# A change to a kernel

A Trainium2 kernel in raw Bass. Each change is traced through the code before it is run; then its result is given, and at the end why.

## The inputs

From the reference program:

~~~python
D_MODEL = 1024
BATCH = 1
SEQ = 256
DEPTH = 1
D_MIX = D_MODEL
ATT_HEADS = 8
ATT_HEAD_DIM = 64
ATT_WIDTH = ATT_HEADS * ATT_HEAD_DIM
DILATED_PATTERNS = ((128, 1), (512, 4), (2048, 16))
Q_BLOCK = 128
ROPE_THETA = 10000.0
GLA_HEADS = 4
GLA_KEY_DIM = 64
GLA_VAL_DIM = 128
GLA_KEY_WIDTH = GLA_HEADS * GLA_KEY_DIM
GLA_VAL_WIDTH = GLA_HEADS * GLA_VAL_DIM
GLA_GATE_RANK = 16
GLA_GATE_NORMALIZER = 16.0
GLA_CHUNK = 64
IN_SPLITS = (ATT_WIDTH, ATT_WIDTH, ATT_WIDTH, GLA_KEY_WIDTH, GLA_KEY_WIDTH,
             GLA_VAL_WIDTH, GLA_VAL_WIDTH, GLA_GATE_RANK)
D_IN = sum(IN_SPLITS)
N_EXPERTS = 32
TOP_K = 4
D_FF = D_MODEL
SWIGLU_LIMIT = 7.0
SWIGLU_ALPHA = 1.702
MOE_BLOCK = 128
NORM_EPS = 1e-6
N_MOD = 6
DN_HEADS = 4
DN_HEAD_DIM = 128
DN_WIDTH = DN_HEADS * DN_HEAD_DIM
DN_CONV = 4
DN_CHUNK = 64
MB_HEADS = 8
MB_HEAD_DIM = 64
MB_WIDTH = MB_HEADS * MB_HEAD_DIM
MB_BLOCK = 256
MB_TOPK = 3
MB_QCHUNK = 32
N_BRANCH = 2
DEPTH_3 = 2
CHUNK = 64
HGRN_BLOCK = 16
A_DK = 128
def setup_inputs(seed=0):
    out = dict(first_inputs(seed))
    for name, value in second_inputs(seed + 1).items():
        if name != "x":
            out[name + "_2"] = value
    for name, value in third_inputs(seed + 2).items():
        if name != "x":
            out[name + "_3"] = value
    return out
def setup_inputs(seed=0):
    import zlib
    import numpy as np
    out = dict(_drawn_inputs(seed))
    spreads = {}
    factors = {'b_gate': 2.745,
     'router_b': 2.98,
     'b_gate_up': 7.382,
     'b_down': 8.0,
     'g_post_ffn': 3.481,
     'g_pre_2': 5.869,
     'g_post_2': 8.0,
     'dn_norm_g_2': 8.0,
     'norm_mix_g_3': 6.987,
     'norm_ffn_g_3': 7.462,
     'hgrn_norm_g_3': 8.0,
     'odd_conv_b_3': 200.0,
     'odd_norm_g_3': 200.0,
     'ffn_conv_b_3': 8.0,
     'final_g_3': 21.263,
     'odd_conv_w_3': 3.844}
    for name, (base, spread) in spreads.items():
        noise = np.random.default_rng([zlib.crc32(name.encode()), seed]).standard_normal(out[name].shape)
        drawn = base * np.exp(spread * noise) if base else spread * noise
        out[name] = jnp.asarray(drawn.astype(out[name].dtype))
    for name, factor in factors.items():
        out[name] = (out[name] * factor).astype(out[name].dtype)
    return out
~~~

## The kernel

This version passes the check below. Parts that the changes do not touch are left out, as marked.

~~~python
from contextlib import ExitStack
import numpy as np
import concourse.bass as bass
from concourse import mybir
ALU = mybir.AluOpType
ACT = mybir.ActivationFunctionType
F32 = mybir.dt.float32
U32 = mybir.dt.uint32
I32 = mybir.dt.int32
AX = mybir.AxisListType
ADD, SUB, MUL, MAX, MIN = ALU.add, ALU.subtract, ALU.mult, ALU.max, ALU.min
D = 1024
# ... lines 13 to 17 left out
def const_table():
# ... lines 19 to 42 left out
    half = 32
# ... lines 44 to 52 left out
    at, cols, n = {}, [], 0
    for name, v in c.items():
        v = np.ascontiguousarray(v, dtype=np.float32)
        at[name] = (n, n + v.shape[1])
        n += v.shape[1]
        cols.append(v)
    return at, np.concatenate(cols, axis=1)
# ... lines 60 to 86 left out
class Tally:
    def __init__(self, sem, at):
        self.sem, self.at, self.n = sem, at, 0
# ... lines 90 to 97 left out
    def name(self, *key):
        self.at.made[key] = (self.sem, self.n)
    def leave(self, *key):
        left = self.at.gone.setdefault(key, [])
        if (self.sem, self.n) not in left:
            left.append((self.sem, self.n))
class Banks:
    def __init__(self, ps, at, lo=0, hi=8):
        self.ps, self.at, self.lo, self.n, self.k = ps, at, lo, hi - lo, 0
        self.user, self.held = [()] * (hi - lo), set()
    def take(self, e, *key, hold=False):
        while self.k % self.n in self.held:
            self.k += 1
        i = self.k % self.n
        self.k += 1
        due = {}
        for user in self.user[i]:
            for sem, n in self.at.leavers(*user):
                due[sem.name] = max(due.get(sem.name, (0, sem)), (n, sem), key=lambda d: d[0])
        for n, sem in due.values():
            e.wait_ge(sem, n)
        self.user[i] = (("bank",) + key,)
        self.at.made[("bank", self.at.variant) + key] = self.lo + i
        if hold:
            self.held.add(i)
        return self.ps[:, self.lo + i, :]
    def drop(self, *key):
        self.held.discard(self.at.made[("bank", self.at.variant) + key] - self.lo)
    def __call__(self, *key):
        return self.ps[:, self.at.number("bank", self.at.variant, *key), :]
class Ring:
    def __init__(self, slots, sems, at, n):
        self.slots, self.sems, self.at, self.k, self.turn = slots, sems, at, 0, list(range(n))
# ... lines 131 to 152 left out
    def load(self, e, src, rows, n, *key):
        self.fetch(e, src.rearrange("(k p) n -> p k n", p=128), rows // 128, *key)
    def tile(self, rows, n, *key):
        return self.slots[self.at.number("slot", *key)][:, 0:rows // 128 * n].rearrange("p (k n) -> p k n", n=n)
# ... lines 157 to 173 left out
def cols(i):
    return slice(i * 128, i * 128 + 128)
HC = [cols(i) for i in range(4)]
# ... lines 177 to 180 left out
def memory(nc, ctx):
    n = [0]
    def sb(name, shape, dt=F32, c=ctx):
        n[0] += 1
        return c.enter_context(nc.sbuf_tensor(f"{name}_{n[0]}", shape, dt))
# ... lines 186 to 201 left out
    m.st = sb("st", [128, 64])
    with ExitStack() as ph:
        f = m.first = Mem()
        f.XN, f.HT = sb("XN", [128, 2, D], c=ph), sb("HT", [128, 8, 256], c=ph)
        f.qT, f.kT = (sb(x, [128, 4, 256], c=ph) for x in ("qT", "kT"))
        f.va = sb("va", [128, 2, 512], c=ph)
        f.qg, f.kg = (sb(x, [128, 2, 256], c=ph) for x in ("qg", "kg"))
# ... lines 209 to 213 left out
        f.O = sb("O", [128, 2, D], c=ph)
# ... lines 215 to 223 left out
        f.XN, f.HT = sb("XN2", [128, 2, D], c=ph), sb("HT2", [128, 8, 256], c=ph)
# ... lines 225 to 235 left out
    with ExitStack() as ph:
        f = m.second = Mem()
        f.XN, f.HT = sb("XN3", [128, 2, D], c=ph), sb("HT3", [128, 8, 256], c=ph)
        f.O, f.zd = sb("O3", [128, 2, D], c=ph), sb("zd", [128, 2, 512], c=ph)
        f.CO, f.BG, f.AD = sb("CO", [128, 12, 256], c=ph), sb("BG", [128, 2, 8], c=ph), sb("AD", [128, 8], c=ph)
        f.zm, f.GC = sb("zm", [128, 2, 512], c=ph), sb("GC", [128, 2, 4, 4], c=ph)
# ... lines 242 to 247 left out
        with ExitStack() as pd:
            f.per = []
            for t in range(2):
                p = Mem()
                p.eR, p.aT, p.qk, p.U, p.T, p.Y, p.kg, p.vb = (
# ... lines 253 to 259 stand in the diff
        f.qa, f.ka, f.lf, f.bcu, f.qb, f.kb = (
            sb("e" + x, [128, 4, 256], c=ph) for x in ("qa", "ka", "lf", "bcu", "qb", "kb"))
        f.ia, f.ga, f.vb = (sb("e" + x, [128, 2, 512], c=ph) for x in ("ia", "ga", "vb"))
        f.SC = sb("SC", [128, 2, 512], c=ph)
        f.K1, f.Q1, f.KT, f.S0 = (sb("e" + x, [128, 512], c=ph) for x in ("K1", "Q1", "KT", "S0"))
        f.ZS, f.O = sb("ZS", [128, 4, 384], c=ph), sb("OE", [128, 2, 512], c=ph)
# ... lines 266 to 274 left out
        f.XN, f.HT = sb("XO3", [128, 2, D], c=ph), sb("HO3", [128, 8, 256], c=ph)
# ... lines 276 to 278 left out
        f.O, f.W, f.dn = sb("OO", [128, 2, D], c=ph), sb("WO", [128, 4, 384], c=ph), sb("dn", [128, 8], c=ph)
# ... lines 280 to 300 left out
def programs(T, out, m, ps, sems, slots, at_c, at):
    pe, act, dve, pool = (Tally(sems[x], at) for x in (
        "psum_ready", "scalar_written", "vector_written", "gpsimd_written"))
    bank = Banks(ps, at)
    ring = Ring(m.SLOTS, slots, at, 4)
    X, MOD, GR, AC2, st, CT, VT, CS, EPSC = m.X, m.MOD, m.GR, m.AC2, m.st, m.CT, m.VT, m.CS, m.EPSC
# ... lines 307 to 309 left out
    def V(name, j=0, k=1):
        return VT[:, VAT[name] + j:VAT[name] + j + k]
    ident, ones = C("ident"), C("ones")
# ... lines 313 to 316 left out
    def own(e, tally):
        if tally.n:
            e.wait_ge(*tally.now)
    def end(tally, who, stage):
        tally.name("end", stage, who)
    def join(e, stage):
        for who in ENGINES:
            sem, n = at("end", stage, who)
            if n:
                e.wait_ge(sem, n)
    def half(j, *key):
        return bank(*key, j - j % 2)[:, j % 2 * 256:j % 2 * 256 + 256]
    def vector_pieces(which):
        i = 0
        for name, r in VECS:
            a = T[name]
            axes = " ".join(f"a{i}" for i in range(len(a.shape)))
            src = a.rearrange(f"{axes} -> ({axes})").rearrange("(r q) -> r q", q=128)
# ... lines 335 to 359 left out
        for i, (dst, src, cleared) in enumerate(vector_pieces(0)):
# ... lines 361 to 388 left out
    def first_put_act(e, k):
        e.wait_ge(*at("first", "f", k))
        for j in range(k, k + 2):
            e.activation(m.first.HT[:, j, :], half(j, "first", "f"), ACT.Identity, bias=MOD[:, 0, j:j + 1],
                         scale=MOD[:, 1, j:j + 1]).then_inc(*act())
# ... lines 394 to 444 left out
        ada_acc_dve(e, 3, lo=256)
# ... lines 446 to 452 left out
        for dst, src, cleared in vector_pieces(1):
# ... lines 454 to 457 left out
    for l, (src, c0, ccol, kind, rest) in enumerate((
            (T["w_mod"][0], 0, 0, "cols", (VAT["b_mod"], VAT["g_pre_mix"], 0)),
            (T["w_mod"][0], 2048, 0, "row", (T["b_mod"][:, 2048:3072], T["g_post_mix"], 1)),
            (T["w_mod"][0], 3072, 0, "moe", (None, None, 1)),
            (T["w_mod"][0], 5120, 0, "row", (T["b_mod"][:, 5120:6144], T["g_post_ffn"], 0)),
            (T["w_ada_2"][0], 0, 8, "cols", (VAT["b_ada_2"], VAT["g_pre_2"], 2)),
# ... lines 464 to 474 left out
    def ada_load(e, n):
        ring.load(e, ADA[n][1][:, ADA[n][2]:ADA[n][2] + 512], 1024, 512, "ada", n)
# ... lines 477 to 486 left out
    ROW_BEFORE, ROWS_LANDED, before, landed = {}, {}, None, 0
# ... lines 488 to 501 left out
    def ada_acc_dve(e, n, ks=range(8), lo=0):
        _, _, _, ccol, _, _, _ = ADA[n]
        i = SIDE[n]
        w = ring.tile(1024, 512, "ada", n)
        if ks[0] == 0:
            e.wait_ge(*at("w", "ada", n))
            if n == 0:
                e.wait_ge(*at("cs"))
            if BEFORE[n] is not None:
                e.wait_ge(*at("ada summed", BEFORE[n]))
        for k in ks:
            acc = AC2[:, 2 * i + k % 2, lo:]
            c = CS[:, ccol + k:ccol + k + 1]
            if k < 2:
                e.tensor_scalar(acc, w[:, k, lo:], c, None, MUL).then_inc(*dve())
            else:
                own(e, dve)
                e.scalar_tensor_tensor(out=acc, in0=w[:, k, lo:], scalar=c, in1=acc, op0=MUL, op1=ADD).then_inc(*dve())
        if ks[-1] < 7:
            return
        dve.leave("w", "ada", n)
        own(e, dve)
        e.tensor_tensor(AC2[:, 2 * i, lo:], AC2[:, 2 * i, lo:], AC2[:, 2 * i + 1, lo:], ADD).then_inc(*dve("ada acc", n))
        if ADA[n][0] == "row":
            own(e, dve)
            e.wait_ge(sems["rows_landed"], ROWS_LANDED[n])
            j = ADA[n][4]
            e.tensor_tensor(AC2[0:1, 2 * i, :], AC2[0:1, 2 * i, :], m.ROW[0:1, 512 * j:512 * j + 512], ADD).then_inc(
                *dve("ada acc", n))
    def ada_sum_pe(e, n):
        kind, _, _, _, j, rest, _ = ADA[n]
        i = SIDE[n]
        b = bank.take(e, "ada", n)
        e.wait_ge(*at("ada acc", n))
        if kind == "cols":
            for f in range(4):
                ins = e.matmul(b[:, f:f + 1], AC2[:, 2 * i, cols(f)], ones[:, 0:1], start=True, stop=True,
                               skip_group_check=True)
        elif kind == "moe":
            rows = slice(64 * (j % 2), 64 * (j % 2) + 64)
            for k in range(8):
                ins = e.matmul(b[rows, k:k + 1], AC2[:, 2 * i, :].rearrange("q (p k) -> q k p", k=8)[:, k, :], ones[:, 0:1],
                               start=True, stop=True, skip_group_check=True)
        else:
            ins = e.matmul(b, ones, AC2[:, 2 * i, :], start=True, stop=True, skip_group_check=True)
        ins.then_inc(*pe("ada summed", n))
# ... lines 548 to 568 left out
    def ada_put_dve(e, n):
# ... lines 570 to 623 left out
    def ada_step_dve(e, n):
        if ADA[n][0] == "row" and ADA[n][4] == 0:
            ada_put_dve(e, n - 1)
            ada_acc_dve(e, n)
        else:
            ada_acc_dve(e, n)
            ada_put_dve(e, n - 1)
# ... lines 631 to 640 left out
    def turn_pe(e, tag, src, n):
        for k in range(0, n, 2):
            b = bank.take(e, tag, "f", k)
            for j in range(2):
                for t in range(2):
                    ins = e.transpose(b[:, j * 256 + t * 128:j * 256 + t * 128 + 128], src(t, k + j), ident)
            ins.then_inc(*pe(tag, "f", k))
    def turned_act(e, tag, dst, n, scale=None, shift=None):
        for k in range(0, n, 4):
            e.wait_ge(*at(tag, "f", k))
            b = bank(tag, "f", k)
            for j in range(2):
                o, i = dst[:, k + j, :], b[:, j * 256:j * 256 + 256]
                if scale is None or scale(k + j) is None:
                    e.activation(o, i, ACT.Copy).then_inc(*act())
                elif shift is None:
                    e.activation(o, i, ACT.Copy, scale=scale(k + j)).then_inc(*act())
                else:
                    e.activation(o, i, ACT.Identity, bias=shift(k + j), scale=scale(k + j)).then_inc(*act())
            act.leave("bank", tag, "f", k)
        act.name(tag, "act")
    def turned_dve(e, tag, dst, n, scale=None, shift=None):
        for k in range(2, n, 4):
            e.wait_ge(*at(tag, "f", k))
            b = bank(tag, "f", k)
            for j in range(2):
                o, i = dst[:, k + j, :], b[:, j * 256:j * 256 + 256]
                if scale is None or scale(k + j) is None:
                    e.tensor_copy(o, i).then_inc(*dve())
                elif shift is None:
                    e.tensor_scalar(o, i, scale(k + j), None, MUL).then_inc(*dve())
                else:
                    e.tensor_scalar(o, i, scale(k + j), shift(k + j), MUL, ADD).then_inc(*dve())
            dve.leave("bank", tag, "f", k)
        dve.name(tag, "dve")
    def features(e, tag):
        e.wait_ge(*at(tag, "act"))
        e.wait_ge(*at(tag, "dve"))
    def feat_pe(e, out_, w, c, n, HT):
        kc = w.shape[1]
        for k in range(kc):
            ins = e.matmul(out_, w[:, k, c:c + n], HT[:, k, :], start=k == 0, stop=k == kc - 1, skip_group_check=True)
        return ins
    def feats_pe(e, tag, wkey, w, n, HT):
        e.wait_ge(*at("w", *wkey))
        for j in range(0, n, 2):
            b = bank.take(e, tag, j)
            for i in range(2):
                ins = feat_pe(e, b[:, i * 256:i * 256 + 256], w, (j + i) * 128, 128, HT)
            ins.then_inc(*pe(tag, j))
        pe.leave("w", *wkey)
    def tok_pe(e, out_, w, c, n, HT, t, k0=0, start=True, stop=True):
# ... lines 693 to 715 left out
    def out_pe(e, tag, parts, OT, step=None, between=None):
        for hf in range(2):
# ... lines 718 to 739 left out
    def squares_act(e, base, t, hf, src, scratch, *to):
        e.activation(scratch, src, ACT.Square, accum_out=st[:, base + 2 * hf + t:base + 2 * hf + t + 1]).then_inc(
            *(act(to[0], "squares", t, hf) if to else act()))
        if hf == 0:
            own(e, act)
            e.activation(st[:, base + 4 + t:base + 5 + t], st[:, base + t:base + t + 1], ACT.Identity, bias=EPSC[:, :],
                         scale=1.0 / D).then_inc(*act())
# ... lines 747 to 751 left out
        for hf in range(2):
# ... lines 753 to 758 left out
        for hf in range(2):
# ... lines 760 to 765 left out
        for hf in range(2):
# ... lines 767 to 796 left out
        for hf, t in ((0, 0), (0, 1), (1, 0)):
# ... lines 798 to 822 left out
        for hf in range(2):
# ... lines 824 to 827 left out
        for hf, t in parts:
# ... lines 829 to 833 left out
        for hf in ((1,) if len(parts) == 3 else (0, 1)):
# ... lines 835 to 847 left out
        for hf, t in parts:
            post_part_act(e, o, scratch, hf, t)
        x_squares_act(e, f, tag, 0)
        for hf in ((1,) if len(parts) == 3 else (0, 1)):
# ... lines 852 to 903 left out
    def attention_dve(e, tag, f, mask, PT, O, step=None):
# ... lines 905 to 934 left out
    def headnorm_act(e, tag, src, nh, SQ, r):
        e.activation(SQ, src, ACT.Square).then_inc(*act(tag, "sq"))
        e.wait_ge(*at(tag, "sum"))
        e.activation(r, r, ACT.Sqrt, bias=EPSC[:, :], scale=1.0 / 128).then_inc(*act(tag, "root"))
    def headnorm_dve(e, tag, src, nh, SQ, r, gate, O, left=()):
        e.wait_ge(*at(tag, "sq"))
        e.tensor_reduce(r, heads(SQ, nh), AX.X, ADD).then_inc(*dve(tag, "sum"))
        e.wait_ge(*at(tag, "root"))
        e.reciprocal(r, r).then_inc(*dve())
        own(e, dve)
        e.tensor_tensor(heads(O, nh), heads(src, nh), ex(r, 128), MUL).then_inc(*dve())
        if left:
            dve.leave("bank", *left)
        own(e, dve)
        e.tensor_tensor(O, O, gate, MUL).then_inc(*dve(tag, "out"))
# ... lines 950 to 1003 left out
        ins = tok_pe(e, bank("out1", hf, t), w, hf * 512, 512, F1.HT, t, 4 * part, part == 0, part == 1)
# ... lines 1005 to 1126 left out
    def turned_half_act(e, name, t, k0, scale=1.0):
# ... lines 1128 to 1141 left out
        e.activation(bb, bb, ACT.Exp, scale=-1.0).then_inc(*act())
# ... lines 1143 to 1146 left out
        e.activation(qd, bb, ACT.Exp, scale=1.0 / 16).then_inc(*act("exp qd"))
        e.activation(ki, bb, ACT.Exp, scale=-1.0 / 16).then_inc(*act("exp ki"))
        e.wait_ge(*at("ke diff"))
        e.activation(ke, ke, ACT.Exp, scale=1.0 / 16).then_inc(*act("exp ke"))
# ... lines 1151 to 1190 left out
        bb, la, qd, ki, ke, qg, kg = (flat3(x) for x in (F1.bb, F1.la, F1.qd, F1.ki, F1.ke, F1.qg, F1.kg))
# ... lines 1192 to 1286 left out
        for i, src in enumerate((T["b_mod"][0, 3072:4096], T["b_mod"][0, 4096:5120], T["g_pre_ffn"][0, :])):
# ... lines 1288 to 1302 left out
    def before(x, n=1):
# ... lines 1304 to 1361 left out
    def gather_act(e, x):
        i, old = side(x), before(x, 2 if x[0] == "pair" else 1)
        after(e, old, "gu", 3)
        for k in range(0, 8, 4):
            e.wait_ge(*at(x, "xe", k))
            for j in range(4):
                e.activation(FM.XE[:, i, k + j, :], bank(x, "xe", k)[:, cols(j)], ACT.Identity, bias=MOD[:, 2, k + j:k + j + 1],
                             scale=MOD[:, 3, k + j:k + j + 1]).then_inc(*act(x, "xe out"))
# ... lines 1370 to 1448 left out
        for hf in range(2):
# ... lines 1450 to 1465 left out
        for hf in range(2):
# ... lines 1467 to 1514 left out
    def more_gather_act(e, x, j):
        e.wait_ge(*at(x, "xe", j, 0))
        for k in range(8):
            e.activation(XM(j)[:, k, :], bank(x, "xe", j, 0)[:, 64 * k:64 * k + 64], ACT.Identity, bias=MOD[:, 2, k:k + 1],
                         scale=MOD[:, 3, k:k + 1]).then_inc(*wide["act"](x, "xe out", j))
# ... lines 1520 to 1785 left out
        bank.user = list(gu_bank.user) + list(bank2.user)
# ... lines 1787 to 1879 left out
    F2 = m.second
    wi2 = T["w_in_2"][0]
    SG = [GR[:, g:g + 2, :].rearrange("p b (j t) -> p b j t", j=4) for g in (0, 3)]
# ... lines 1883 to 1889 stand in the diff
    def out_sync(e, tag, src, parts, n):
        for hf in range(2):
            for s, (rows, k0) in enumerate(parts):
                if n is not None:
                    ada_load(e, n + hf)
                ring.load(e, src[k0 * 128:k0 * 128 + rows, hf * 512:hf * 512 + 512], rows, 512, tag, hf, s)
# ... lines 1896 to 1900 left out
    def second_sync(e):
        for n, (c, width, name) in enumerate(((0, 512, "cv0"), (512, 512, "cv1"), (1024, 512, "cv2"), (1536, 520, "zd"),
                                              (2056, 512, "qm"), (2568, 512, "km"), (3080, 512, "vm"), (3592, 512, "zm"))):
            ada_load(e, 16 + n)
            ring.load(e, wi2[:, c:c + width], 1024, width, name)
            if n == 1:
                tables_again(e)
        for hf in range(2):
# ... lines 1909 to 1924 stand in the diff
            i, j = s // 4, s % 4
            if j == 0:
                e.wait_ge(*at("w", "sg", i))
            b = bank.take(e, "sg", s)
# ... lines 1929 to 1940 stand in the diff
            b = bank.take(e, "unit", g, i)
            e.matmul(b, ones, SQ2[:, 512 * i:512 * i + 512], start=True, stop=True, skip_group_check=True).then_inc(
                *pe("unit", g, i))
    def unit_act(e, g):
        e.wait_ge(*at("unit", g, 1))
        for i in range(2):
            e.activation(SQ2[:, 512 * i:512 * i + 512], bank("unit", g, i), ACT.Ln, bias=EPSC[:, :]).then_inc(*act())
            act.leave("bank", "unit", g, i)
        own(e, act)
        e.activation(SQ2[:, :], SQ2[:, :], ACT.Exp, scale=-0.5).then_inc(*act("unit", g, "root"))
# ... lines 1951 to 1955 left out
    def square_act(e, g):
        e.activation(SQ2[:, :], conv_out(g), ACT.Square).then_inc(*act("unit", g, "square"))
    def by_heads_pe(e, b, lhs, rhs):
        for hd in range(4):
            ins = e.matmul(b[:, HC[hd]], lhs(hd), rhs(hd), start=True, stop=True, skip_group_check=True)
        return ins
    def inverse_pe(e, t, s):
# ... lines 1963 to 1969 left out
        if s == 1:
            bk, bq = bank.take(e, "dk", t), bank.take(e, "dq", t)
            by_heads_pe(e, bk, lambda hd: kT2[:, hd, tok], lambda hd: kT2[:, hd, tok])
            by_heads_pe(e, bq, lambda hd: kT2[:, hd, tok], lambda hd: qT2[:, hd, tok]).then_inc(*pe("dkq", t))
        if s == 2:
            b = bank.take(e, "dU", t)
            e.wait_ge(*at("U", t, 0))
# ... lines 1977 to 1985 left out
        if 3 <= s < 13 and s % 2:
            i = (s - 3) // 2
            b = bank.take(e, "dw", t, i)
            e.wait_ge(*at("left", t, i))
            e.wait_ge(*at("T", t, i))
            by_heads_pe(e, b, lambda hd: W[i % 2][:, HC[hd]], lambda hd: p.T[:, HC[hd]]).then_inc(*pe("dw", t, i))
        if 4 <= s < 13 and s % 2 == 0:
            i = (s - 4) // 2
            if i:
                e.wait_ge(*at("U", t, i))
            if i < 4:
                b2 = bank.take(e, "dT", t, i)
                e.wait_ge(*at("dY", t, i))
                by_heads_pe(e, b2, lambda hd: p.U[:, HC[hd]], lambda hd: p.Y[:, HC[hd]]).then_inc(*pe("dT", t, i))
            b = bank.take(e, "dV", t, i)
            if i == 4:
                e.wait_ge(*at("dY", t, i))
            by_heads_pe(e, b, lambda hd: p.Y[:, HC[hd]], lambda hd: p.U[:, HC[hd]]).then_inc(*pe("dV", t, i))
        if s == 13:
# ... lines 2005 to 2010 stand in the diff
            e.wait_ge(*at("dr", t))
            e.activation(p.eR[:, :], bank("dr", t), ACT.Exp).then_inc(*act("eR", t))
            e.wait_ge(*at("d diff", t))
            e.activation(W5[t], W5[t], ACT.Exp).then_inc(*act("d exp", t))
        if s == 2:
            e.wait_ge(*at("dU", t))
            e.activation(p.T[:, :], bank("dU", t), ACT.Copy).then_inc(*act("T", t, 0))
            act.leave("bank", "dU", t)
        if 3 <= s < 13 and s % 2:
            i = (s - 3) // 2
            e.wait_ge(*at("dw", t, i))
            e.activation(p.Y[:, :], bank("dw", t, i), ACT.Copy).then_inc(*act("dY", t, i))
            act.leave("bank", "dw", t, i)
        if s == 13:
# ... lines 2025 to 2030 stand in the diff
        def left(i):
            if i >= 2:
                e.wait_ge(*at("dw", t, i - 2))
            own(e, dve)
            e.tensor_tensor(heads(W[i % 2], 4), heads(p.aT[:, :], 4), bc(C(f"H{2 << i}"), 4), MUL).then_inc(*dve("left", t, i))
        if s == 0:
            e.tensor_tensor(heads(W5[t], 4), bc(C("U64"), 4), ex(F2.BG[:, t, 4:8], 128), MUL).then_inc(*dve())
            e.tensor_tensor(heads(W6[t], 4), bc(ident, 4), ex(F2.BG[:, t, 0:4], 128), MUL).then_inc(*dve("d in", t))
        if s == 1:
            e.wait_ge(*at("dr", t))
            e.wait_ge(*at("eR", t))
# ... lines 2042 to 2045 left out
        if s == 2:
# ... lines 2047 to 2058 left out
            e.tensor_tensor(heads(p.U[:, :], 4), bc(ident, 4), heads(W6[t], 4), SUB).then_inc(*dve("U", t, 0))
        if s == 3:
# ... lines 2061 to 2063 left out
            e.tensor_tensor(p.qk[:, :], bank("dq", t), W5[t], MUL).then_inc(*dve())
# ... lines 2065 to 2067 left out
            e.tensor_tensor(heads(p.kg[:, :], 4), heads(bank("dkt", t), 4), ex(F2.GC[:, t, 2, :], 128), MUL).then_inc(*dve())
            dve.leave("bank", "dkt", t)
            e.tensor_tensor(heads(p.vb[:, :], 4), heads(bank("dvt", t), 4), ex(F2.BG[:, t, 0:4], 128), MUL).then_inc(*dve())
            dve.leave("bank", "dvt", t)
            left(0)
        if 3 <= s < 13 and s % 2:
            i = (s - 3) // 2
            if i < 4:
                left(i + 1)
        if 4 <= s < 13 and s % 2 == 0:
# ... lines 2078 to 2081 left out
                dve.leave("bank", "dT", t, i)
            e.wait_ge(*at("dV", t, i))
            e.tensor_tensor(p.U[:, :], p.U[:, :], bank("dV", t, i), SUB).then_inc(*dve("U", t, i + 1))
            dve.leave("bank", "dV", t, i)
# ... lines 2086 to 2091 stand in the diff
            if g:
                ada_sum_pe(e, 15 + g)
            feats_pe(e, ("cv", g), (f"cv{g}",), ring.tile(1024, 512, f"cv{g}"), 4, F2.HT)
        ada_sum_pe(e, 18)
        w = ring.tile(1024, 520, "zd")
        e.wait_ge(*at("w", "zd"))
        for t in range(2):
            b = bank.take(e, "zd", t)
            tok_pe(e, b, w, 0, 512, F2.HT, t).then_inc(*pe("zd", t))
# ... lines 2101 to 2105 left out
        for g, name in ((0, "qm"), (1, "km")):
            ada_sum_pe(e, 19 + g)
            feats_pe(e, name, (name,), ring.tile(1024, 512, name), 4, F2.HT)
# ... lines 2109 to 2115 left out
        ins.then_inc(*pe("gc"))
        for n, name in ((21, "vm"), (22, "zm")):
            ada_sum_pe(e, n)
            toks_pe(e, name, (name,), ring.tile(1024, 512, name), F2.HT)
# ... lines 2120 to 2167 stand in the diff
        norm_pe(e, m.even, "even")
        end(pe, "pe", "second")
    def second_act(e):
        features(e, "second")
# ... lines 2172 to 2183 left out
        e.activation(F2.BG[:, :, 0:4], F2.BG[:, :, 0:4], ACT.Sigmoid).then_inc(*act())
# ... lines 2185 to 2187 left out
        e.activation(sp, sp, ACT.Exp, scale=-1.0).then_inc(*act())
# ... lines 2189 to 2197 left out
        copy_feats_act(e, "km", 4, lambda j, p: e.activation(F2.km[:, j, :], p, ACT.Copy))
# ... lines 2199 to 2201 left out
            e.activation(F2.GC[:, t, 1, :], F2.GC[:, t, 0, :], ACT.Exp).then_inc(*act())
            e.activation(F2.GC[:, t, 2, :], F2.GC[:, t, 2, :], ACT.Exp).then_inc(*act("gc", "exp", t))
        copy_toks_act(e, "vm", lambda t, p: e.activation(F2.vm[:, t, :], p, ACT.Copy))
        copy_toks_act(e, "zm", lambda t, p: e.activation(F2.zm[:, t, :], p, ACT.Silu))
# ... lines 2206 to 2235 stand in the diff
        for g in range(3):
            if g:
                ada_step_dve(e, 16 + g)
            else:
                ada_acc_dve(e, 16)
            e.wait_ge(*at(("cv", g), "out"))
            ci = F2.CI[g % 2]
            for j in range(4):
                f = 4 * g + j
                e.tensor_scalar(F2.CO[:, f, :], ci[:, j, 0:256], V("conv_w_2", f), None, MUL).then_inc(*dve())
# ... lines 2246 to 2277 left out
            e.scalar_tensor_tensor(out=F2.GC[:, t, 1, :], in0=F2.GC[:, t, 1, :], scalar=-1.0, in1=BG[:, t, 0:4], op0=MUL,
                                   op1=MUL).then_inc(*dve())
        ada_step_dve(e, 22)
        ada_step_dve(e, 23)
# ... lines 2282 to 2326 stand in the diff
        post_norm_dve(e, "out2", 2, m.even, "even", 3, (lambda e: ada_step_dve(e, 28), lambda e: ada_step_dve(e, 29)))
        end(dve, "dve", "second")
    FE = m.even
# ... lines 2330 to 2355 left out
    def stick_piece_pe(e, s):
# ... lines 2357 to 2363 left out
        else:
            feat_pe(e, b[:, 0:256], w, i * 128, 128, FE.HT).then_inc(*pe(name, i))
        if i == (1 if name == "evb" else 3):
            pe.leave("w", name)
    def stick_piece_act(e, s):
# ... lines 2369 to 2371 left out
        if name == "evb":
            e.activation(FE.vb[:, i, :], b, ACT.Copy).then_inc(*act(name, "out"))
        elif name == "eqb":
            e.activation(FE.qb[:, i, :], b[:, 0:256], ACT.Copy, scale=float(128 ** -0.5)).then_inc(*act(name, "out"))
# ... lines 2376 to 2378 left out
    def even_pe(e):
        features(e, "even")
        for n, name in enumerate(("eqa", "elf", "eia", "ega")):
            ada_sum_pe(e, 29 + n)
            if n < 2:
                feats_pe(e, name, (name,), ring.tile(1024, 512, name), 4, FE.HT)
# ... lines 2385 to 2404 left out
        for hd in range(4):
# ... lines 2406 to 2411 left out
        for hd in range(4):
# ... lines 2413 to 2427 left out
        for hd in range(4):
# ... lines 2429 to 2434 left out
        for hd in range(4):
# ... lines 2436 to 2454 left out
        e.activation(flat4(FE.ka), flat4(FE.lf), ACT.Sigmoid, scale=-1.0).then_inc(*act("eka"))
        e.activation(bcu, flat4(FE.lf), ACT.Abs).then_inc(*act())
        own(e, act)
        e.activation(bcu, bcu, ACT.Exp, scale=-1.0).then_inc(*act())
# ... lines 2459 to 2469 left out
        for hd in range(4):
# ... lines 2471 to 2483 left out
        e.activation(lk, lk, ACT.Exp, scale=-1.0).then_inc(*act())
# ... lines 2485 to 2493 left out
        for hd in range(4):
# ... lines 2495 to 2545 left out
        for c0 in (0, 256):
# ... lines 2547 to 2550 left out
        for hd in range(4):
# ... lines 2552 to 2555 left out
        for c0 in (0, 256):
# ... lines 2557 to 2570 left out
    def ffn_pe(e, layer):
        f, tag = m.ffn[layer], f"ffn{layer}"
        features(e, tag)
        for name in ("fa", "fg"):
            for g, n in GROUPS:
# ... lines 2576 to 2578 left out
                feats_pe(e, key, key, ring.tile(1024, 128 * n, *key), n, f.HT)
# ... lines 2580 to 2627 left out
    FO = m.odd
# ... lines 2629 to 2634 left out
        for hf in range(2):
            ring.load(e, wio[:, 1024 + 512 * hf:1536 + 512 * hf], 1024, 512, "ov", hf)
        for hf in range(2):
            ring.load(e, wio[:, 2048 + 512 * hf:2560 + 512 * hf], 1024, 512, "og", hf)
        out_sync(e, "outo", T["odd_w_out_3"][0], ((1024, 0),), None)
    def odd_pool(e):
        src = T["odd_gate_b_3"].rearrange("a (g p) -> (a g) p", p=8)
# ... lines 2642 to 2645 left out
        hf, t = s // 2, s % 2
# ... lines 2647 to 2651 left out
        ins = tok_pe(e, bank("og", hf, t), w[:, ks[0]:ks[-1] + 1, :], 0, 512, FO.HT, t, ks[0], ks[0] == 0, ks[-1] == 7)
# ... lines 2653 to 2666 left out
        hf, t = s // 2, s % 2
# ... lines 2668 to 2670 left out
    def odd_pe(e):
# ... lines 2672 to 2679 left out
        feats_pe(e, ("oqk", 0), ("oqk", 0), ring.tile(1024, 512, "oqk", 0), 4, FO.HT)
# ... lines 2681 to 2686 left out
        feats_pe(e, ("oqk", 1), ("oqk", 1), ring.tile(1024, 512, "oqk", 1), 4, FO.HT)
        for hf in range(2):
# ... lines 2689 to 2731 left out
        e.activation(BS, BS, ACT.Exp, scale=-1.0).then_inc(*act())
# ... lines 2733 to 2745 left out
        for hf in range(2):
# ... lines 2747 to 2772 left out
    def odd_dve(e):
# ... lines 2774 to 2805 left out
        for g in range(2):
# ... lines 2807 to 2827 left out
            for t in range(2):
                for i in range(0, 4, 2):
                    h0 = 4 * g + i
                    dn = FO.dn[:, 0:2]
# ... lines 2832 to 2865 left out
        for hf in range(2):
# ... lines 2867 to 2950 left out
    T = {}
    for name, shape in shapes.items():
        T[name] = nc.dram_tensor(f"in_{name}", shape, F32, kind="ExternalInput").ap()
# ... lines 2954 to 2967 left out
~~~

## The check

Each version is built for the chip and then run in the instruction-level simulator with its race detector on. The run must end, and the outputs must be finite and agree with the reference within bounds. A version can fail by a data race, a semaphore race, a deadlock, NaN or inf, wrong values, a read of memory that it has not written, or a refusal by the build. The simulator fills memory that was never written with NaN and refuses most reads of bytes that still belong to an earlier tile.

## Change 1, to the kernel above

~~~diff
--- before.py
+++ after.py
@@ -253,7 +253,7 @@
                     sb(f"d{x}{t}", [128, 512], c=pd) for x in ("eR", "aT", "qk", "U", "T", "Y", "kg", "vb"))
                 p.vn, p.wT, p.qg, p.kb = p.Y, p.T, p.aT, f.O[:, t, 0:512]
                 f.per.append(p)
-        f.OT, f.MX = sb("OT3", [128, 8, 256], c=ph), sb("MX", [128, 8, 256], c=ph)
+        f.OT, f.MX = f.HT, sb("MX", [128, 8, 256], c=ph)
     with ExitStack() as ph:
         f = m.even = Mem()
         f.XN, f.HT = sb("XE3", [128, 2, D], c=ph), sb("HE3", [128, 8, 256], c=ph)
@@ -1883,7 +1883,7 @@
     SQ2 = F2.XN[:, 1, :]
     PT2 = F2.XN[:, 1, :].rearrange("p (h n) -> p h n", h=4)
     qT2, kT2, vT2 = F2.CO[:, 0:4, :], F2.CO[:, 4:8, :], F2.CO[:, 8:12, :]
-    S2 = F2.zm[:, 0, :]
+    S2 = [F2.zm[:, n % 2, :] for n in range(4)]
     W5, W6 = ([F2.XN[:, t, h * 512:h * 512 + 512] for t in range(2)] for h in range(2))
     def conv_out(g):
         return F2.CO[:, 4 * g:4 * g + 4, :].rearrange("p j t -> p (j t)")
@@ -1909,16 +1909,16 @@
             for br in range(2):
                 c = 4104 + 1024 * br + 512 * hf
                 ring.load(e, wi2[:, c:c + 512], 1024, 512, "sg", 2 * hf + br)
-        for hf in range(2):
-            for br, src in enumerate((T["w_proj_dn_2"][0], T["w_proj_mb_2"][0])):
-                ada_load(e, 24 + 2 * hf + br)
-                ring.load(e, src[:, 512 * hf:512 * hf + 512], 512, 512, "proj", 2 * hf + br)
+        for n, i in enumerate((1, 3, 0, 2)):
+            src = (T["w_proj_dn_2"][0], T["w_proj_mb_2"][0])[i % 2]
+            ada_load(e, 24 + n)
+            ring.load(e, src[:, 512 * (i // 2):512 * (i // 2) + 512], 512, 512, "proj", i)
         out_sync(e, "out2", T["w_out_2"][0], ((1024, 0),), 28)
     def second_pool(e):
         e.dma_start(F2.AD[:, 0:4], T["a_log_2"].broadcast_to([128, 4])).then_inc(sems["decay_landed"], 16)
         e.dma_start(F2.AD[:, 4:8], T["dt_bias_2"].broadcast_to([128, 4])).then_inc(sems["decay_landed"], 16)
         ada_step_pool(e, 16)
-        for stage in ("second a", "second b", "second c", "second"):
+        for stage in ("second a", "second"):
             end(pool, "pool", stage)
     def sg_piece_pe(e, s):
         if s < 16:
@@ -1929,12 +1929,37 @@
             feat_pe(e, b[:, 0:256], ring.tile(1024, 512, "sg", i), j * 128, 128, F2.HT).then_inc(*pe("sg", s))
             if j == 3:
                 pe.leave("w", "sg", i)
-    def sg_piece_act(e, s):
+    def sg_piece_act(e, s, func=ACT.Copy):
         if 1 <= s < 17:
             i, j = (s - 1) // 4, (s - 1) % 4
             e.wait_ge(*at("sg", s - 1))
-            e.activation(SG[i // 2][:, i % 2, j, :], bank("sg", s - 1)[:, 0:256], ACT.Copy).then_inc(*act("sg", "out"))
+            e.activation(SG[i // 2][:, i % 2, j, :], bank("sg", s - 1)[:, 0:256], func).then_inc(*act("sg", "out"))
             act.leave("bank", "sg", s - 1)
+    def merge_act(e, hf, br, n):
+        sg = SG[hf][:, br, 0:n, :]
+        e.activation(sg, sg, ACT.Sigmoid).then_inc(*act())
+    def turn_heads_pe(e, name, t, c0):
+        b = bank.take(e, name, t)
+        for k in range(4):
+            ins = e.transpose(b[:, cols(k)], F2.O[:, t, c0 + k * 128:c0 + k * 128 + 128], ident)
+        ins.then_inc(*pe(name, t))
+    def turn_heads_act(e, name, t, k0, scale=1.0):
+        e.wait_ge(*at(name, t))
+        e.activation(F2.OT[:, k0:k0 + 4, cols(t)], bank(name, t).rearrange("p (k q) -> p k q", k=4), ACT.Copy,
+                     scale=scale).then_inc(*act(name, "out"))
+        act.leave("bank", name, t)
+    def proj_piece_pe(e, i, j):
+        if j == 0:
+            e.wait_ge(*at("w", "proj", i))
+        b = bank.take(e, "proj piece", i, j)
+        feat_pe(e, b[:, 0:256], ring.tile(512, 512, "proj", i), j * 128, 128, F2.OT[:, 4:8, :]).then_inc(*pe("proj piece", i, j))
+        if j == 3:
+            pe.leave("w", "proj", i)
+    def proj_piece_dve(e, i, j):
+        e.wait_ge(*at("proj piece", i, j))
+        to = SG[i // 2][:, 1, j, :]
+        e.tensor_tensor(to, bank("proj piece", i, j)[:, 0:256], to, MUL).then_inc(*dve())
+        dve.leave("bank", "proj piece", i, j)
     def unit_pe(e, g):
         e.wait_ge(*at("unit", g, "square"))
         for i in range(2):
@@ -2005,6 +2030,8 @@
             b = bank.take(e, "dwT", t)
             e.wait_ge(*at("U", t, 5))
             by_heads_pe(e, b, lambda hd: p.kb[:, HC[hd]], lambda hd: p.U[:, HC[hd]]).then_inc(*pe("dwT", t))
+            b = bank.take(e, "du", t)
+            by_heads_pe(e, b, lambda hd: p.U[:, HC[hd]], lambda hd: p.vb[:, HC[hd]]).then_inc(*pe("du", t))
     def inverse_act(e, t, s):
         p = F2.per[t]
         if s == 1:
@@ -2025,6 +2052,9 @@
             e.wait_ge(*at("dwT", t))
             e.activation(p.wT[:, :], bank("dwT", t), ACT.Copy).then_inc(*act("wT", t))
             act.leave("bank", "dwT", t)
+            e.wait_ge(*at("du", t))
+            e.activation(p.vb[:, :], bank("du", t), ACT.Copy).then_inc(*act("u", t))
+            act.leave("bank", "du", t)
     def inverse_dve(e, t, s):
         p, tok = F2.per[t], cols(t)
         W = (W5[t], W6[t])
@@ -2086,6 +2116,58 @@
         if s == 13:
             own(e, dve)
             e.tensor_tensor(heads(p.qg[:, :], 4), qT2[:, :, tok], heads(p.eR[:, :], 4), MUL).then_inc(*dve("qg", t))
+    def new_state_pe(e, n):
+        t, rw = n // 2, slice(64 * (n % 2), 64 * (n % 2) + 64)
+        p = F2.per[t]
+        v = p.vn if n else p.vb
+        e.wait_ge(*(at("vn", n) if n else at("u", 0)))
+        b = bank.take(e, "dS", n)
+        by_heads_pe(e, b, lambda hd: p.kg[rw, HC[hd]], lambda hd: v[rw, HC[hd]]).then_inc(*pe("dS", n))
+    def by_state_pe(e, n):
+        t, c0 = n // 2, 64 * (n % 2)
+        p, rw = F2.per[t], slice(c0, c0 + 64)
+        e.wait_ge(*at("wT", t))
+        e.wait_ge(*at("S2", n))
+        b = bank.take(e, "dn", n)
+        for hd in range(4):
+            ins = e.matmul(b[rw, HC[hd]], p.wT[:, hd * 128 + c0:hd * 128 + c0 + 64], S2[n][:, HC[hd]], start=True, stop=True,
+                           skip_group_check=True)
+        ins.then_inc(*pe("dn", n))
+    def chunk_out_pe(e, n):
+        t, c0 = n // 2, 64 * (n % 2)
+        p, rw = F2.per[t], slice(c0, c0 + 64)
+        v = p.vn if n else p.vb
+        if n % 2 == 0:
+            bank.take(e, "do", t, hold=True)
+            if t:
+                bank.drop("do", 0)
+            e.wait_ge(*at("qg", t))
+        if n:
+            e.wait_ge(*at("vn", n))
+        bo = bank("do", t)
+        for hd in range(4):
+            cc = slice(hd * 128 + c0, hd * 128 + c0 + 64)
+            if n:
+                e.matmul(bo[rw, HC[hd]], p.qg[:, cc], S2[n][:, HC[hd]], start=True, stop=False, skip_group_check=True)
+            ins = e.matmul(bo[rw, HC[hd]], p.qk[rw, cc], v[rw, HC[hd]], start=n == 0, stop=True, skip_group_check=True)
+        ins.then_inc(*pe("do", n))
+        if n == 3:
+            bank.drop("do", 1)
+    def recurrence_pe(e):
+        new_state_pe(e, 0)
+        chunk_out_pe(e, 0)
+        proj_piece_pe(e, 1, 1)
+        by_state_pe(e, 1)
+        proj_piece_pe(e, 1, 2)
+        new_state_pe(e, 1)
+        chunk_out_pe(e, 1)
+        by_state_pe(e, 2)
+        proj_piece_pe(e, 1, 3)
+        new_state_pe(e, 2)
+        chunk_out_pe(e, 2)
+        by_state_pe(e, 3)
+        proj_piece_pe(e, 3, 0)
+        chunk_out_pe(e, 3)
     def second_pe(e):
         features(e, "second")
         for g in range(3):
@@ -2120,48 +2202,37 @@
         end(pe, "pe", "second a")
         join(e, "second a")
         attention_pe(e, "att2", F2, F2.qm, F2.km, F2.vm, PT2, sg_piece_pe)
-        end(pe, "pe", "second b")
-        join(e, "second b")
-        for s in range(14):
+        ada_sum_pe(e, 23)
+        for t in range(2):
+            inverse_pe(e, t, 0)
+            inverse_pe(e, t, 1)
+            sg_piece_pe(e, 10 + t)
+        for s in range(2, 14):
             for t in range(2):
                 inverse_pe(e, t, s)
             sg_piece_pe(e, 10 + s)
-        e.wait_ge(*at("S2", 0))
-        for n in range(4):
-            t, c0 = n // 2, 64 * (n % 2)
-            p, rw = F2.per[t], slice(c0, c0 + 64)
-            b = bank.take(e, "dn", n)
-            if n % 2 == 0:
-                e.wait_ge(*at("wT", t))
-                e.wait_ge(*at("qg", t))
-            if n:
-                e.wait_ge(*at("S2", n))
-            for hd in range(4):
-                cc = slice(hd * 128 + c0, hd * 128 + c0 + 64)
-                e.matmul(b[rw, HC[hd]], p.U[:, cc], p.vb[:, HC[hd]], start=True, stop=False, skip_group_check=True)
-                ins = e.matmul(b[rw, HC[hd]], p.wT[:, cc], S2[:, HC[hd]], start=False, stop=True, skip_group_check=True)
-            ins.then_inc(*pe("dn", n))
-            if n % 2 == 0:
-                bo = bank.take(e, "do", t, hold=True)
-            e.wait_ge(*at("vn", n))
-            for hd in range(4):
-                cc = slice(hd * 128 + c0, hd * 128 + c0 + 64)
-                e.matmul(bo[rw, HC[hd]], p.qg[:, cc], S2[:, HC[hd]], start=True, stop=False, skip_group_check=True)
-                ins = e.matmul(bo[rw, HC[hd]], p.qk[rw, cc], p.vn[rw, HC[hd]], start=False, stop=True, skip_group_check=True)
-            ins.then_inc(*pe("do", n))
-            if n % 2:
-                bank.drop("do", t)
-            if n < 3:
-                b = bank.take(e, "dS", n)
-                by_heads_pe(e, b, lambda hd: p.kg[rw, HC[hd]], lambda hd: p.vn[rw, HC[hd]]).then_inc(*pe("dS", n))
-        end(pe, "pe", "second c")
-        join(e, "second c")
-        turn_pe(e, "OT2", lambda t, k: F2.O[:, t, cols(k)], 8)
-        features(e, "OT2")
-        for i in range(4):
-            ada_sum_pe(e, 23 + i)
-            feats_pe(e, ("proj", i), ("proj", i), ring.tile(512, 512, "proj", i), 4,
-                     F2.OT[:, 4 * (i % 2):4 * (i % 2) + 4, :])
+            if s == 8:
+                ada_sum_pe(e, 24)
+            if s == 9:
+                e.wait_ge(*at("att2", "gated"))
+                for t in range(2):
+                    turn_heads_pe(e, "att2 turned", t, 512)
+            if s == 10:
+                ada_sum_pe(e, 25)
+        e.wait_ge(*at("att2 turned", "out"))
+        proj_piece_pe(e, 1, 0)
+        recurrence_pe(e)
+        ada_sum_pe(e, 26)
+        proj_piece_pe(e, 3, 1)
+        e.wait_ge(*at(("hn2", 0), "out"))
+        turn_heads_pe(e, "heads2 turned", 0, 0)
+        proj_piece_pe(e, 3, 2)
+        proj_piece_pe(e, 3, 3)
+        e.wait_ge(*at(("hn2", 1), "out"))
+        turn_heads_pe(e, "heads2 turned", 1, 0)
+        e.wait_ge(*at("heads2 turned", "out"))
+        for i in (0, 2):
+            feats_pe(e, ("proj", i), ("proj", i), ring.tile(512, 512, "proj", i), 4, F2.OT[:, 0:4, :])
         e.wait_ge(*at("mx"))
         steps = iter((27, 28))
         out_pe(e, "out2", ((1024, 0),), F2.MX, lambda e: ada_sum_pe(e, next(steps)))
@@ -2206,30 +2277,68 @@
         end(act, "act", "second a")
         join(e, "second a")
         attention_act(e, "att2", F2, sg_piece_act)
-        end(act, "act", "second b")
-        join(e, "second b")
-        for s in range(14):
+        sg_piece_act(e, 10)
+        for t in range(2):
+            inverse_act(e, t, 1)
+            sg_piece_act(e, 11 + t, (ACT.Copy, ACT.Sigmoid)[t])
+        for s in range(2, 14):
             for t in range(2):
                 inverse_act(e, t, s)
-            sg_piece_act(e, 10 + s)
-        for n in range(4):
-            t, rw = n // 2, slice(64 * (n % 2), 64 * (n % 2) + 64)
-            e.wait_ge(*at("dn", n))
-            e.activation(F2.per[t].vn[rw, :], bank("dn", n)[rw, :], ACT.Copy).then_inc(*act("vn", n))
-            act.leave("bank", "dn", n)
-            if n % 2:
-                e.wait_ge(*at("do", n))
-                if t:
-                    e.wait_ge(*at(("hn2", 0), "sum"))
-                headnorm_act(e, ("hn2", t), bank("do", t), 4, SQ2[:, 0:512], st[:, 44 + 4 * t:48 + 4 * t])
-        end(act, "act", "second c")
-        join(e, "second c")
-        turned_act(e, "OT2", F2.OT, 8, lambda k: V("dn_norm_g_2") if k < 4 else None)
-        for hf in range(2):
-            for br in range(2):
-                e.activation(SG[hf][:, br, :, :], SG[hf][:, br, :, :], ACT.Sigmoid).then_inc(*act("merge", hf))
+            sg_piece_act(e, 11 + s, ACT.Sigmoid)
+            if s in (5, 7, 11):
+                merge_act(e, *{5: (0, 1, 4), 7: (0, 0, 4), 11: (1, 0, 3)}[s])
+            if s == 9:
+                for t in range(2):
+                    turn_heads_act(e, "att2 turned", t, 4)
+        act.name("merge")
+        for t in range(2):
+            e.wait_ge(*at("do", 2 * t + 1))
+            if t:
+                e.wait_ge(*at(("hn2", 0), "sum"))
+            headnorm_act(e, ("hn2", t), bank("do", t), 4, SQ2[:, 0:512], st[:, 44 + 4 * t:48 + 4 * t])
+        for t in range(2):
+            turn_heads_act(e, "heads2 turned", t, 0, V("dn_norm_g_2"))
         post_norm_act(e, "out2", F2.O[:, 0, 0:512], m.even, "even", 3)
         end(act, "act", "second")
+    def headnorm2_dve(e, t):
+        headnorm_dve(e, ("hn2", t), bank("do", t), 4, SQ2[:, 0:512], st[:, 44 + 4 * t:48 + 4 * t], F2.zd[:, t, :],
+                     F2.O[:, t, 0:512], left=("do", t))
+    def state_dve(e, n):
+        own(e, dve)
+        e.wait_ge(*at("dS", n))
+        if n == 0:
+            e.tensor_copy(S2[1], bank("dS", 0)).then_inc(*dve("S2", 1))
+        else:
+            c = 64 * (n % 2) + 63
+            for hd in range(4):
+                e.scalar_tensor_tensor(out=S2[n + 1][:, HC[hd]], in0=S2[n][:, HC[hd]],
+                                       scalar=F2.per[n // 2].eR[:, hd * 128 + c:hd * 128 + c + 1],
+                                       in1=bank("dS", n)[:, HC[hd]], op0=MUL, op1=ADD).then_inc(*dve("S2", n + 1))
+        dve.leave("bank", "dS", n)
+    def new_values_dve(e, n):
+        p, rw = F2.per[n // 2], slice(64 * (n % 2), 64 * (n % 2) + 64)
+        e.wait_ge(*at("dn", n))
+        e.wait_ge(*at("u", n // 2))
+        e.tensor_tensor(p.vn[rw, :], p.vb[rw, :], bank("dn", n)[rw, :], ADD).then_inc(*dve("vn", n))
+        dve.leave("bank", "dn", n)
+    def recurrence_dve(e):
+        proj_piece_dve(e, 1, 0)
+        ada_acc_dve(e, 26, range(2))
+        state_dve(e, 0)
+        proj_piece_dve(e, 1, 1)
+        ada_acc_dve(e, 26, range(2, 3))
+        new_values_dve(e, 1)
+        ada_acc_dve(e, 26, range(3, 4))
+        state_dve(e, 1)
+        proj_piece_dve(e, 1, 2)
+        ada_acc_dve(e, 26, range(4, 5))
+        new_values_dve(e, 2)
+        ada_acc_dve(e, 26, range(5, 6))
+        state_dve(e, 2)
+        proj_piece_dve(e, 1, 3)
+        ada_acc_dve(e, 26, range(6, 7))
+        new_values_dve(e, 3)
+        ada_acc_dve(e, 26, range(7, 8))
     def second_dve(e):
         e.memset(F2.CI[0][:, :, 0:3], 0.0).then_inc(*dve())
         e.memset(F2.CI[1][:, :, 0:3], 0.0).then_inc(*dve("ci cleared"))
@@ -2282,45 +2391,43 @@
         end(dve, "dve", "second a")
         join(e, "second a")
         e.wait_ge(sems["tables_landed"], 32)
+        inverse_dve(e, 0, 0)
         attention_dve(e, "att2", F2, lambda t: C(f"CB{t}"), PT2, lambda t: F2.O[:, t, 512:1024])
-        own(e, dve)
-        for t in range(2):
-            e.tensor_tensor(F2.O[:, t, 512:1024], F2.O[:, t, 512:1024], F2.zm[:, t, :], MUL).then_inc(*dve())
-        end(dve, "dve", "second b")
-        join(e, "second b")
-        for s in range(14):
+        inverse_dve(e, 1, 0)
+        ada_put_dve(e, 23)
+        for t in range(2):
+            inverse_dve(e, t, 1)
+            inverse_dve(e, t, 2)
+        for s in range(3, 14):
             for t in range(2):
                 inverse_dve(e, t, s)
-        e.memset(S2, 0.0).then_inc(*dve("S2", 0))
-        for n in range(4):
-            t, c0 = n // 2, 64 * (n % 2)
-            if n < 3:
-                e.wait_ge(*at("dS", n))
-                own(e, dve)
-                for hd in range(4):
-                    e.scalar_tensor_tensor(out=S2[:, HC[hd]], in0=S2[:, HC[hd]],
-                                           scalar=F2.per[t].eR[:, hd * 128 + c0 + 63:hd * 128 + c0 + 64],
-                                           in1=bank("dS", n)[:, HC[hd]], op0=MUL, op1=ADD).then_inc(*dve("S2", n + 1))
-                dve.leave("bank", "dS", n)
-            if n % 2:
-                headnorm_dve(e, ("hn2", t), bank("do", t), 4, SQ2[:, 0:512], st[:, 44 + 4 * t:48 + 4 * t], F2.zd[:, t, :],
-                             F2.O[:, t, 0:512], left=("do", t))
-        end(dve, "dve", "second c")
-        join(e, "second c")
-        turned_dve(e, "OT2", F2.OT, 8, lambda k: V("dn_norm_g_2") if k < 4 else None)
+            if s == 3:
+                for t in range(2):
+                    e.tensor_tensor(F2.O[:, t, 512:1024], F2.O[:, t, 512:1024], F2.zm[:, t, :], MUL).then_inc(*dve("att2", "gated"))
+                ada_acc_dve(e, 24)
+            if s == 5:
+                ada_acc_dve(e, 25)
+            if s == 9:
+                ada_put_dve(e, 24)
+            if s == 11:
+                ada_put_dve(e, 25)
+        e.wait_ge(*at("merge"))
+        recurrence_dve(e)
+        headnorm2_dve(e, 0)
+        for j in range(3):
+            proj_piece_dve(e, 3, j)
+        headnorm2_dve(e, 1)
+        proj_piece_dve(e, 3, 3)
         for hf in range(2):
-            for br in range(2):
-                i = 2 * hf + br
-                ada_step_dve(e, 24 + i)
-                if br == 0:
-                    e.wait_ge(*at("merge", hf))
-                for j in range(4):
-                    if j % 2 == 0:
-                        e.wait_ge(*at(("proj", i), j))
-                    to = F2.MX[:, 4 * hf + j, :] if br == 0 else SG[hf][:, 1, j, :]
-                    e.tensor_tensor(to, half(j, ("proj", i)), SG[hf][:, br, j, :], MUL).then_inc(*dve())
-                    if j % 2:
-                        dve.leave("bank", ("proj", i), j - 1)
+            if hf == 0:
+                ada_put_dve(e, 26)
+                ada_acc_dve(e, 27)
+            for j in range(4):
+                if j % 2 == 0:
+                    e.wait_ge(*at(("proj", 2 * hf), j))
+                e.tensor_tensor(F2.MX[:, 4 * hf + j, :], half(j, ("proj", 2 * hf)), SG[hf][:, 0, j, :], MUL).then_inc(*dve())
+                if j % 2:
+                    dve.leave("bank", ("proj", 2 * hf), j - 1)
             mx = F2.MX[:, 4 * hf:4 * hf + 4, :]
             own(e, dve)
             e.tensor_tensor(mx, mx, SG[hf][:, 1, :, :], ADD).then_inc(*dve("mx"))
~~~

### Trace

1. The diff in order.
 - `f.OT` becomes `f.HT`. `MX` is now the only tile allocated after `pd` closes.
 - `S2` becomes a list that alternates `zm[:,0]` and `zm[:,1]`.
 - Projection weights load in the order 1, 3, 0, 2, with ada 24..27 between them.
 - Pool drops stages "second b" and "second c"; the other engines drop those ends and joins too.
 - New helpers: `sg_piece_act` with a func, `merge_act`, `turn_heads_*`, `proj_piece_*`.
 - `inverse_*` at s=13 gains bank "du" and an ACT rewrite of `p.vb`.
 - The recurrence is split over PE and DVE, with banks dS, dn, do.
 - The PE, ACT and DVE bodies are reordered, with ada 23..27 moved earlier.

2. OT over HT: can ACT overwrite HT while PE still reads it? The readers are `sg_piece_pe` pieces up to 15. The calls are 10 and 11, then `10 + s` for s=2..13, so piece 15 is issued at s=5. `turn_heads_act` waits for ("att2 turned", t), issued at PE s=9. The Trainium skill's TensorE page says matmuls start and complete in program order, so the count implies piece 15 has finished. Planes 0:4 are written later still. Closed.

3. sg numbering. ACT call s handles piece s-1. After attention the calls are 10 (sg9), 11 (sg10, Copy), 12 (sg11, Sigmoid) and 13..16 at s=2..5 (sg12..15, Sigmoid). Pieces 0..10 are raw.
 - The merges are (0,1,4), (0,0,4) and (1,0,3). They cover pieces 4..7, 0..3 and 8..10, so each is sigmoided exactly once.
 - `merge_act` has no `own`. At s=5 ACT has already waited for ("dw",t,0). PE issued that after waiting for ("T",t,0), an ACT count beyond those Copies, and sg10 is covered the same way by s=11. The read is ordered through PE.
 - DVE waits for "merge", named after the loop.

4. XN use. `W5[0]`, `W6[0]` are XN[:,0,:]; PT2 and SQ2 are XN[:,1,:]. `inverse_dve(e, 0, 0)` before attention touches row 0 only. `inverse_dve(e, 1, 0)` runs after attention, when DVE has consumed PE's last outputs. Most of the attention body is left out, so another use of row 0 there cannot be checked.

5. Removed joins: do `pd` tiles overlap attention tiles with no order? Lines 242 to 247 are left out. Attention operands qm, km, vm are read by PE. ACT's first `pd` write, eR, follows "dr" from PE, behind attention on the same queue; DVE's own `pd` writes wait for "dr" and "eR". MX now covers the first `pd` tiles (eR0, aT0, qk0, U0). Its writes wait for ("proj",0), which PE issues after `chunk_out_pe(e, 3)`. Closed as far as printed.

6. Gating lost its `own`. `left(0)` and `left(1)` at s=3 call `own(e, dve)` for both t beforehand, which covers the attention writes of O. PE's transpose waits for ("att2","gated"), whose last naming is t=1. zm is read here and rewritten as S2 only by later DVE instructions, behind `own`.

7. Arithmetic.
 - Formerly vn = Uᵀvb + wTᵀS. Now u = Uᵀvb over all 128 rows goes into vb after the "du" wait, and vn = u + dn.
 - For n=0 S is zero, so `v = p.vb`, `S2[1]` is a copy of dS, and the output needs only qk·u with `start=n == 0`.
 - For n=1..3 qg·S2 starts and qk·vn adds. Each head finishes before the next `start` clears bits, and the chunks sit in different quadrants.
 - The decay columns 63 and 127 match the old `c0 + 63`.

8. S2 slots: S2[1]=zm1, S2[2]=zm0, S2[3]=zm1. `state_dve(2)` overwrites zm1 while PE may read S2[1]? It waits for ("dS",2), issued after `by_state_pe(e, 1)` and `chunk_out_pe(e, 1)`. Closed. vn rows of t=0, 0:64 hold old Y but are never read as vn.

9. Wait cycle in the recurrence. PE: dS0, do0, pr11, dn1 (needs S2 1), pr12, dS1 (needs vn 1), do, dn2 (S2 2), pr13, dS2 (vn 2), do1, dn3 (S2 3), pr30, do (vn 3). DVE: pr10, state0, pr11, nv1, state1, pr12, nv2, state2, pr13, nv3. Every wait points to an earlier item of the other list.

10. Banks, with s=13 on 0..3: pr10 4, dS0 5, do0 6 held, pr11 7, dn1 0, pr12 1, dS1 2, dn2 3, pr13 4, dS2 5.
 - do1 skips held 6 and takes 7, where pr11 has been left. dn3 0, pr30 1, ada26 2, pr31 3, turned0 4, pr32 5.
 - pr33 takes 6 and waits for do0's leave by `headnorm2_dve(e, 0)`, which DVE runs before proj 3. turned1 takes 7, freed by headnorm 1.
 - proj 2's first bank is 2 and needs `ada_put_dve(e, 26)`, placed before DVE touches proj 0. No cycle.

11. The takes of dr, db, dk, dq, sg10 and sg11 go round the eight banks, so ada23's bank comes up again before s=2, and that take waits for `ada_put_dve(e, 23)`, which depends only on `ada_sum_pe(e, 23)`. At s=2 the dkt0 bank might wait for dq0, which DVE leaves at s=3. That DVE step prints qk from dq before the kg and vb reads; where it waits for dkt is left out. A cycle there is not shown.
 - ada24 at PE s=8 is reused at s=10; its put at DVE s=9 needs only earlier PE work. ada25 is reused at s=13 and put at s=11.

12. Ada sums: `ada_acc_dve(e, 25)` at DVE s=5 precedes sum 24 at PE s=8. One AC2 side would deadlock; `SIDE` is left out, though AC2 is indexed per side. acc 26 is split over 0..1, 2, ..., 7, which covers each k once.

13. Weight ring, taken as four slots in turn: ada24 follows sg0, proj1 sg1, ada25 sg2, proj3 sg3 (left at PE s=5), ada26 ada24, proj0 proj1 (left in the recurrence), ada27 ada25, proj2 proj3 (left at pr33). Each release comes before its dependent use, and odd i uses OT 4:8 as before.

14. headnorm scratch SQ2[:,0:512] is W5[1], last read by dw at s=11; ACT writes it after "do" 1. t=1 waits for ("hn2",0) "sum". kb in O is read by dwT before headnorm writes O.

15. Weighing: no fault follows from the printed lines. What remains lies in left-out lines, chiefly SIDE and the dq/dkt order. The riskiest new access is ACT's write of OT over HT, closed by `e.wait_ge(*at(name, t))` on a PE count past the last sg piece. The forecast is a pass.

Verdict before the run: it passes the check (chance of passing: 77 in 100).

### Result

The version passed the check. It also gave the right result on a Trainium2 chip.

## Why change 1 passed

A near version deadlocked:

~~~text
DeadlockException: Deadlock detected!
simulate(): machine quiescent with 6 timeline(s) still parked — deadlock:
  Core 0: PE waits for DVE, DVE waits for PE.
  The program has branches, so an instruction said to be still to come may never run.
  Core 0: PE is stuck at I-12108 (EventSemaphore, just before kernel.py:2149): vector_written (Sem102) is 1941 and must be >= 1947. DVE I-25105 (TensorTensor, kernel.py:2320) would add 1, but comes 1 instruction after I-25104, where DVE is stuck; 655 more instructions would add to it.
[cut]
~~~

From that version to this one:

~~~diff
--- before.py
+++ after.py
@@ -2140,4 +2140,6 @@
         if n % 2 == 0:
             bank.take(e, "do", t, hold=True)
+            if t:
+                bank.drop("do", 0)
             e.wait_ge(*at("qg", t))
         if n:
@@ -2150,6 +2152,6 @@
             ins = e.matmul(bo[rw, HC[hd]], p.qk[rw, cc], v[rw, HC[hd]], start=n == 0, stop=True, skip_group_check=True)
         ins.then_inc(*pe("do", n))
-        if n % 2:
-            bank.drop("do", t)
+        if n == 3:
+            bank.drop("do", 1)
     def recurrence_pe(e):
         new_state_pe(e, 0)
~~~

The place most easily broken is the bank of "do" 1. In `chunk_out_pe`, `bank.take(e, "do", t, hold=True)` runs while "do" 0 is still in `held`, so `take` passes over that bank; only then does `bank.drop("do", 0)` release it.

The near version dropped "do" 0 at the end of chunk 1. Counting on from "do" 0, the takes are proj piece (1,1), dn1, proj piece (1,2), dS1, dn2, proj piece (1,3), dS2: seven. The eighth, "do" 1, lands on the bank of "do" 0 and waits for `left=("do", t)` in `headnorm2_dve(e, 0)`. DVE reaches that only after `new_values_dve(e, 3)`, which needs ("dn", 3), and PE issues that after `chunk_out_pe(e, 2)`.

The message fits: PE is parked in front of a matmul, and DVE is one instruction before a TensorTensor, likely that of `new_values_dve`. The gap from 1941 to 1947 is six: the new values, the last ada 26 multiply-add, the ada 26 sum, the reduce, the reciprocal, and the multiply after which the bank is left. That count takes ada 26 as not a "row", which no printed line shows.

The rule comes from the code: `take` waits for all leavers of the bank's last user.

The trace in hindsight. The forecast was right. Step 10 decided it: "do1 skips held 6 and takes 7" is exactly what separates this version from the deadlocked one, and step 9's order of PE and DVE shows why. Step 15 ranked the write of OT over HT as riskiest, while the near version broke at the "do" bank. Steps 4, 5, 11, 12 and 13 rested partly on left-out lines (attention, the `pd` aliases, dq and dkt, `SIDE`, the ring). The simulator pass settles those doubts for that run, and the chip run gave the right result.

To carry over. When a held accumulator bank in a rotating pool is followed by a second one, count the takes between them: if the second lands on the first's bank, check that the engine which frees it does not first need work queued behind that take.
